# A change to a kernel

A Trainium2 kernel in raw Bass for eight cores. Each change is traced through the code before it is run; then its result is given, and at the end why.

## The inputs

From the reference program:

~~~python
D_MODEL = 1024
BATCH = 4
SEQ = 4096
DEPTH = 1
DEC_BATCH = 16
DEC_SEQ = 16
PAST_LEN = 2048
CHUNK = 64
D_MIX = D_MODEL
D_POOL = D_MIX // 2
D_CONV = D_MIX - D_POOL
POOL_WINDOWS = (2, 4, 8, 16)
N_POOL_GROUPS = len(POOL_WINDOWS)
POOL_GROUP = D_POOL // N_POOL_GROUPS
POOL_STATE = max(POOL_WINDOWS) - 1
N_CONV_HEADS = 8
CONV_WIDTH = 3
CONV_STATE = CONV_WIDTH - 1
D_IN = D_POOL + 3 * D_CONV
N_MEM = 256
N_XHEADS = 4
XHEAD_DIM = D_MODEL // N_XHEADS
D_FF = 4 * D_MODEL
EPS = 1e-6
kernel_name = 'hybrid_pool_conv_stream_encoder_step'
def setup_inputs(seed: int = 0) -> dict:
    key = jax.random.key(seed)
    ks = iter(jax.random.split(key, 40))
    def nrm(shape, scale):
        return jax.random.normal(next(ks), shape, jnp.float32) * scale
    def gain(shape):
        return 1.0 + nrm(shape, 0.05)
    L = DEPTH
    return {
        'x_prompt': nrm((BATCH, SEQ, D_MODEL), 1.0),
        'x_sample': nrm((DEC_BATCH, DEC_SEQ, D_MODEL), 1.0),
        'state_pool': nrm((L, DEC_BATCH, POOL_STATE, D_POOL), 1.0),
        'state_conv': nrm((L, DEC_BATCH, CONV_STATE, D_CONV), 1.0),
        'cache_mem_k': nrm((L, DEC_BATCH, N_MEM, N_XHEADS, XHEAD_DIM), 1.0),
        'cache_mem_v': nrm((L, DEC_BATCH, N_MEM, N_XHEADS, XHEAD_DIM), 1.0),
        'mem_prompt': nrm((BATCH, N_MEM, D_MODEL), 1.0),
        'g_mix_pre': gain((L, D_MODEL)),
        'w_in': nrm((L, D_MODEL, D_IN), D_MODEL ** -0.5),
        'w_pool': nrm((L, N_POOL_GROUPS, POOL_GROUP, POOL_GROUP), POOL_GROUP ** -0.5),
        'pool_scale': 0.5 + nrm((L, D_POOL), 0.1),
        'w_conv': nrm((L, CONV_WIDTH, D_CONV), CONV_WIDTH ** -0.5),
        'g_pool_out': gain((L, D_POOL)),
        'g_conv_out': gain((L, D_CONV)),
        'w_out': nrm((L, D_MIX, D_MODEL), D_MIX ** -0.5),
        'g_mix_post': gain((L, D_MODEL)),
        'g_mem': gain((L, D_MODEL)),
        'w_k': nrm((L, D_MODEL, N_XHEADS, XHEAD_DIM), D_MODEL ** -0.5),
        'w_v': nrm((L, D_MODEL, N_XHEADS, XHEAD_DIM), D_MODEL ** -0.5),
        'g_x_pre': gain((L, D_MODEL)),
        'w_q': nrm((L, D_MODEL, N_XHEADS, XHEAD_DIM), D_MODEL ** -0.5),
        'w_co': nrm((L, N_XHEADS, XHEAD_DIM, D_MODEL), D_MODEL ** -0.5),
        'g_x_post': gain((L, D_MODEL)),
        'g_ff_pre': gain((L, D_MODEL)),
        'w_up': nrm((L, D_MODEL, D_FF), D_MODEL ** -0.5),
        'w_down': nrm((L, D_FF, D_MODEL), D_FF ** -0.5),
        'g_ff_post': gain((L, D_MODEL)),
    }
~~~

## The kernel

This version passes the check below. Parts that the changes do not touch are left out, as marked.

~~~python
import numpy as np
import concourse.bass as bass
import concourse.mybir as mybir
from concourse.bass_utils import run_bass_kernel_spmd
F32 = mybir.dt.float32
BF16 = mybir.dt.bfloat16
AF = mybir.ActivationFunctionType
ALU = mybir.AluOpType
_ESZ = {F32: 4, BF16: 2, mybir.dt.int32: 4, mybir.dt.uint8: 1}
def _esz(dt):
    return _ESZ[dt]
def ap_rects(ap):
    t = ap.tensor
    name = t.name
    esz = _esz(ap.dtype)
    a = list(ap.ap)
    off = int(ap.offset)
    space = str(t.space)
    if "DRAM" in space.upper() or "HBM" in space.upper():
        lo = off
        hi = off
        for st, cnt in a:
# ... lines 23 to 32 left out
        c0 = off % rowlen
# ... lines 34 to 39 left out
    c0 = off % rowlen
# ... lines 41 to 71 left out
def _ov(r, q):
    return r[0] < q[1] and q[0] < r[1] and r[2] < q[3] and q[2] < r[3]
def _covers(big, small):
    return big[0] <= small[0] and big[1] >= small[1] and big[2] <= small[2] and big[3] >= small[3]
class Op:
    __slots__ = ("eng", "idx", "fn", "is_dma", "deps", "needs_signal", "sigval",
                 "sem", "semval", "name")
    def __init__(self, eng, fn, is_dma, name):
        self.eng = eng
        self.fn = fn
        self.is_dma = is_dma
        self.deps = {}
        self.needs_signal = False
        self.sigval = None
        self.sem = None
        self.semval = None
        self.name = name
# ... lines 89 to 106 left out
    def __init__(self, rect, writer, readers):
        self.rect = rect
        self.writer = writer
        self.readers = readers
class Prog:
    ENGS = ["pe", "act", "dve", "pool", "sp"]
    def __init__(self, nc, n_dma_sems=None):
        self.nc = nc
        self.ops = {e: [] for e in self.ENGS}
        self.state = {}
        self.n_dma_sems = n_dma_sems or {"sp": 20, "pool": 10, "act": 6}
        self.dma_rr = {e: 0 for e in self.ENGS}
        self.dma_last = {}
    def add(self, eng, fn, reads=(), writes=(), dma=False, name=""):
        op = Op(eng, fn, dma, name)
        op.idx = len(self.ops[eng])
        self.ops[eng].append(op)
        rkey = ("dma", id(op)) if dma else eng
        for ap in reads:
            tn, rects = ap_rects(ap)
            recs = self.state.setdefault(tn, [])
            for rect in rects:
                for rec in recs:
                    if _ov(rec.rect, rect):
                        if rec.writer is not None and rec.writer is not op:
                            op.deps.setdefault(rec.writer, "raw")
                            if op.deps[rec.writer] != "raw":
                                op.deps[rec.writer] = "raw"
                        rec.readers = [q for q in rec.readers if q[0] != rkey or not _covers(rect, q[1])]
                        rec.readers.append((rkey, rect, op))
        for ap in writes:
            tn, rects = ap_rects(ap)
            recs = self.state.setdefault(tn, [])
            for rect in rects:
                keep = []
                for rec in recs:
                    if _ov(rec.rect, rect):
                        if rec.writer is not None and rec.writer is not op:
                            op.deps.setdefault(rec.writer, "war")
                        for _, rr, rd in rec.readers:
                            if rd is not op and _ov(rr, rect):
                                op.deps.setdefault(rd, "war")
                        for piece in _minus(rec.rect, rect):
                            keep.append(Rec(piece, rec.writer, [q for q in rec.readers if _ov(q[1], piece)]))
                        continue
                    keep.append(rec)
                keep.append(Rec(rect, op, []))
                recs[:] = keep
        if dma:
            n = self.n_dma_sems[eng]
            slot = self.dma_rr[eng] % n
            self.dma_rr[eng] += 1
            prev = self.dma_last.get((eng, slot))
            op.sem = (eng, slot)
            op.semval = 16 if prev is None else prev.semval + 16
            if prev is not None:
                op.deps.setdefault(prev, "war")
            self.dma_last[(eng, slot)] = op
        return op
    def emit(self, final_wait_eng="sp"):
# ... lines 167 to 191 left out
        for e in ("pe", "act", "dve", "pool"):
            esem[e] = stack.enter_context(nc.semaphore("s_" + e))
        dsem = {}
        for e, n in self.n_dma_sems.items():
            for s in range(n):
                if (e, s) in self.dma_last:
                    dsem[(e, s)] = stack.enter_context(nc.semaphore("d_%s_%d" % (e, s)))
# ... lines 199 to 229 left out
            def _(eng):
                run("pe", eng)
            @block.scalar
            def _(eng):
                run("act", eng)
            @block.vector
            def _(eng):
                run("dve", eng)
            @block.gpsimd
            def _(eng):
                run("pool", eng)
            @block.sync
            def _(eng):
                run("sp", eng)
        stack.close()
    def stats(self):
        return {e: len(self.ops[e]) for e in self.ENGS}
NCORES = 8
D = 1024
TP = 2048
EPS = 1e-6
RING = 6
XH = 16
NB = 8
XW = 16 + NB * 128 + 32
MW = NB * 128 + 32
UW = 16 + NB * 128 + 64
VW = 2 + NB * 128 + 36
U_TILES = [[(0, 272), (272, 528), (528, 784), (784, 1072)], [(16, 528), (528, 1040)]]
A_TILES = [[(14, 368), (368, 720), (720, 1072)], [(16, 528), (528, 1040)]]
P_TILES = [[(0, 528), (528, 1072)], [(16, 528), (528, 1040)]]
P_AT = [(12, 16), (4, 8)]
MAP_AT = [[[(1, 8), (1, 9), (1, 10), (1, 11)], [(2, 3), (2, 5), (2, 7), (2, 9)], [(2, 11), (3, 0), (3, 2), (3, 4)]],
          [[(1, 4), (1, 5), (1, 6), (1, 7)], [(2, 2), (2, 3), (2, 4), (2, 5)]]]
F_TILES = [[(16, 368), (368, 720), (720, 1072)], [(16, 528), (528, 1040)]]
Q_TILES = [F_TILES[0], [(16, 400), (400, 784), (784, 1040)]]
SMP = "s"
# ... lines 267 to 279 left out
def build_program():
    nc = bass.Bass("TRN2", target_bir_lowering=False)
    P = Prog(nc, n_dma_sems={"sp": 24, "pool": 12, "act": 2})
    def din(name, shape, dt=F32):
        return nc.dram_tensor(name, list(shape), dt, kind="ExternalInput")
    def dout(name, shape, dt=F32):
        return nc.dram_tensor(name, list(shape), dt, kind="ExternalOutput")
# ... lines 287 to 301 left out
    kvsc = nc.dram_tensor("kvsc", [128, 2048], BF16, kind="Internal")
    vwsc = nc.dram_tensor("vwsc", [2, 128, 4096], BF16, kind="Internal")
    def sb(name, shape, dt=F32):
        return nc.alloc_sbuf_tensor(name, list(shape), dt)
    X = sb("X", [128, (NB + 1) * D])
    stg = sb("stg", [128, 2 * D])
    xT = sb("xT", [128, 8 * XW], BF16)
    mg = sb("mg", [128, 9216], BF16)
    un = sb("un", [128, 16896])
    ring = [sb("ring%d" % i, [128, 4096], BF16) for i in range(RING)]
    gp = sb("gp", [128, D])
    xsb = sb("xsb", [128, 2 * D], BF16)
    idf = sb("idf", [128, 128]); idb = sb("idb", [128, 128], BF16)
# ... lines 315 to 319 left out
    st = sb("st", [128, 16 * 8]); ast = sb("ast", [128, 11 * 12])
    psel = sb("psel", [128, 544])
    hu = sb("hu", [128, 64]); hv = sb("hv", [128, 8])
    psum = nc.alloc_psum_tensor("psum", [128, 4096], F32)
    psumb = psum.bitcast(BF16)
    unb = un.bitcast(BF16)
    mgf = mg.bitcast(F32)
    stgb = stg.bitcast(BF16)
    xsbf = xsb.bitcast(F32)
    def uf(off, n):
        return un[:, off // 4: off // 4 + n]
    def ub(off, n):
        return unb[:, off // 2: off // 2 + n]
# ... lines 333 to 336 left out
    def pick(ids):
        i = min(ids, key=lambda k: lru[k])
        lru_n[0] += 1
        lru[i] = lru_n[0]
        return i
    def bank():
        i = pick(bset[0])
        return psum[:, i * 512:(i + 1) * 512]
    def tbank():
        i = pick(tset[0])
        return psum[:, i * 512:(i + 1) * 512], psumb[:, i * 1024:(i + 1) * 1024]
    def pair():
        i = min((0, 2, 4), key=lambda k: max(lru[k], lru[k + 1]))
        lru_n[0] += 1
        lru[i] = lru[i + 1] = lru_n[0]
        return psum[:, i * 512:(i + 2) * 512]
    def mm(out, lhsT, rhs, start, stop):
        P.add("pe", lambda e: e.matmul(out, lhsT=lhsT, rhs=rhs, start=start, stop=stop),
              reads=[lhsT, rhs], writes=[out])
    def tr(out, in_, idn):
        P.add("pe", lambda e: e.transpose(out=out, in_=in_, identity=idn), reads=[in_, idn], writes=[out])
    def act(out, in_, func, scale=1.0, bias=None, accum=None):
        rd = [in_]
        wr = [out]
        kw = {}
        if bias is not None:
            kw["bias"] = bias
            rd.append(bias)
        if not isinstance(scale, float):
            rd.append(scale)
        if accum is not None:
            kw["accum_out"] = accum
            wr.append(accum)
        P.add("act", lambda e: e.activation(out=out, in_=in_, func=func, scale=scale, **kw), reads=rd, writes=wr)
    def tt(out, in0, in1, op):
        P.add("dve", lambda e: e.tensor_tensor(out=out, in0=in0, in1=in1, op=op), reads=[in0, in1], writes=[out])
    def ts(out, in0, s1, op0):
        rd = [in0] + ([] if isinstance(s1, float) else [s1])
        P.add("dve", lambda e: e.tensor_scalar(out=out, in0=in0, scalar1=s1, scalar2=None, op0=op0),
              reads=rd, writes=[out])
    def stt(out, in0, scalar, in1, op0, op1):
        rd = [in0, in1] + ([] if isinstance(scalar, float) else [scalar])
        P.add("dve", lambda e: e.scalar_tensor_tensor(out=out, in0=in0, scalar=scalar, in1=in1, op0=op0, op1=op1),
              reads=rd, writes=[out])
    def vcopy(out, in_):
        P.add("dve", lambda e: e.tensor_copy(out=out, in_=in_), reads=[in_], writes=[out])
    def vrecip(out, in_):
        P.add("dve", lambda e: e.reciprocal(out=out, in_=in_), reads=[in_], writes=[out])
    def vnegmax(out, in_):
        P.add("dve", lambda e: e.tensor_reduce(out=out, in_=in_, axis=mybir.AxisListType.X, op=ALU.max, negate=True),
              reads=[in_], writes=[out])
    def vmemset(ap, v):
        P.add("dve", lambda e: e.memset(ap, v), writes=[ap])
    def dma(q, out, in_, rd=True, wr=True):
        P.add(q, lambda e: e.dma_start(out=out, in_=in_), reads=[in_] if rd else [], writes=[out] if wr else [],
              dma=True)
    now = [0]
    inside = [False]
    order = [0]
    due = []
    def later(n, fn):
        order[0] += 1
        due.append((now[0] + n + (0 if inside[0] else 1), order[0], fn))
    def tick():
        now[0] += 1
        inside[0] = True
        while True:
            ready = [d for d in due if d[0] <= now[0]]
            if not ready:
                break
            d = min(ready, key=lambda r: r[0:2])
            due.remove(d)
            d[2]()
        inside[0] = False
    def drain():
        while due:
            tick()
    seq = _blocks()
    class Stream:
        def __init__(self):
            self.issued = 0
            self.pos = 0
            self.avail = list(range(RING))
            self.slot_of = {}
            self.held = []
        def view(self, i):
            return ring[self.slot_of[i]][:, :].rearrange("p (kc n) -> p kc n", kc=8)
        def load_first(self):
            wn, r, c = seq[0]
            self.slot_of[0] = self.avail.pop(0)
            dst = self.view(0)
            for k in range(2):
                src = wd[wn][r * 1024 + k * 512:r * 1024 + (k + 1) * 512, c * 512:(c + 1) * 512].rearrange(
                    "(kc p) n -> p kc n", p=128)
                d = dst[:, k * 4:(k + 1) * 4, :]
                P.add("pool", lambda e, src=src, d=d: e.dma_start(out=d, in_=src), reads=[halo] if k == 0 else [],
                      writes=[d], dma=True)
            self.issued = 1
            return dst[:, 0:4, :]
        def load(self, after=None):
            while self.issued < len(seq) and self.avail:
                wn, r, c = seq[self.issued]
                self.slot_of[self.issued] = self.avail.pop(0)
                if wn == "vw":
                    dma("pool", ring[self.slot_of[self.issued]][:, :], vwsc[c])
                    self.issued += 1
                    continue
                src = wd[wn][r * 1024:(r + 1) * 1024, c * 512:(c + 1) * 512].rearrange("(kc p) n -> p kc n", p=128)
                dst = self.view(self.issued)
                P.add("pool", lambda e, src=src, dst=dst: e.dma_start(out=dst, in_=src),
                      reads=[] if after is None else [after], writes=[dst], dma=True)
                self.issued += 1
        def next(self):
            i = self.pos
            self.pos += 1
            self.held.append(i)
            return self.view(i)
        def keep(self, k=0):
            return self.slot_of[self.held.pop(k)]
        def give(self, slot):
            self.avail.append(slot)
            self.load()
        def free(self, k=0):
            i = self.held.pop(k)
            self.avail.append(self.slot_of[i])
            self.load()
    stream = Stream()
    def rows(blk):
        return 32 if blk == SMP else 128
    def xcol(blk):
        return 16 + NB * 128 if blk == SMP else 16 + 128 * blk
    def Xs(blk):
        k = NB if blk == SMP else blk
        return X[0:rows(blk), k * D:(k + 1) * D]
    def stat(k, j, r):
        return st[0:r, k * 8 + j:k * 8 + j + 1]
    def skey(blk):
        return NB if blk == SMP else blk
    def rstd(ss, t, o, n):
        act(t, ss, AF.Ln, scale=1.0 / n, bias=epsb[0:t.shape[0], 0:1])
        act(o, t, AF.Exp, scale=-0.5)
    xs_rr = [0]
    def pre_a(Xap, r, key, on_act=False, xs=None, junk=None):
        if xs is None:
            k = xs_rr[0] % 2
            xs_rr[0] += 1
            xs = xsb[0:r, k * D:(k + 1) * D]
        act(xs if junk is None else junk, Xap, AF.Square, accum=stat(key, 3, r))
        rstd(stat(key, 3, r), stat(key, 4, r), stat(key, 5, r), D)
        if on_act:
            act(xs, Xap, AF.Copy, scale=stat(key, 5, r))
        else:
            ts(xs, Xap, stat(key, 5, r), ALU.mult)
        return xs
    def turn_rows(xs, r):
        tb = tbank()[1]
        for c in range(8):
            tr(tb[:, c * 128:c * 128 + r], xs[:, c * 128:(c + 1) * 128], idb[0:r, 0:r])
        return tb
    def pre_b(xs, r, gi, dst3):
        gain_out(turn_rows(xs, r), r, gi, dst3)
    def gain_out(tb, r, gi, dst3):
        src = tb.rearrange("p (c t) -> p c t", c=8)[:, :, 0:r]
        gb = gcs[:, gi * 8:(gi + 1) * 8].unsqueeze(2).to_broadcast([128, 8, r])
        tt(dst3, src, gb, ALU.mult)
    xT3 = xT[:, :].rearrange("p (c t) -> p c t", c=8)
    mg3 = mg[:, 0:8 * MW].rearrange("p (c t) -> p c t", c=8)
    def proj(w, jj, lo, hi):
        out = bank()[:, 0:hi - lo]
        for kc in range(8):
            mm(out, w[:, kc, jj * 128:(jj + 1) * 128], xT3[:, kc, lo:hi], kc == 0, kc == 7)
        return out
    WCO = lambda k, cc: pvt[:, 4 + k * 4 + cc: 5 + k * 4 + cc]
    GCO = lambda cc: pvt[:, 20 + cc:21 + cc]
    def load_gp(n):
        dma("sp", gp[:, :], gd[n][0:1, :].broadcast_to([128, D]), rd=False)
    U_OFF = 0
    V_OFF = 4 * UW * 4
    P_OFF = V_OFF + 4 * VW * 4
    S_OFF = P_OFF + 4 * MW * 2
    SW = [592, 528]
    sA_OFF = S_OFF
    sB_OFF = [sA_OFF + 16 * w for w in SW]
    SQ_OFF = [sB_OFF[g] + 12 * SW[g] for g in range(2)]
    RF_OFF = [o + 3072 for o in SQ_OFF]
# ... lines 522 to 525 left out
    US = lambda g, lo, hi: U3[:, g, 16 + NB * 128:UW].rearrange("p (b c) -> p b c", b=2)[:, :, lo:hi]
    VS = lambda g, lo, hi: V3[:, g, 2 + NB * 128:VW].rearrange("p (b c) -> p b c", b=2)[:, :, lo:hi]
    PEND = 16 + NB * 128
    def b2(ap):
        return ap.rearrange("p (b c) -> p b c", b=2)
    def ev_u(g, ps, lo, hi, on_dve):
        h1 = min(hi, PEND)
        if on_dve:
            vcopy(U3[:, g, lo:h1], ps[:, 0:h1 - lo])
        else:
            act(U3[:, g, lo:h1], ps[:, 0:h1 - lo], AF.Copy)
        if hi > PEND:
            act(US(g, 16, 32), b2(ps[:, PEND - lo:hi - lo]), AF.Copy)
    def ev_C(cc, ps, lo, hi):
        l1 = max(lo, 14)
        h1 = min(hi, PEND)
        act(V3[:, cc, l1 - 14:h1 - 14], ps[:, l1 - lo:h1 - lo], AF.Copy)
        if hi > PEND:
            act(VS(cc, 2, 18), b2(ps[:, PEND - lo:hi - lo]), AF.Copy)
    def ev_h(cc, ps, lo, hi):
        l1 = max(lo, 14)
        h1 = min(hi, PEND)
        v = V3[:, cc, l1 - 14:h1 - 14]
        tt(v, ps[:, l1 - lo:h1 - lo], v, ALU.mult)
        if hi > PEND:
            v = VS(cc, 2, 18)
            tt(v, b2(ps[:, PEND - lo:hi - lo]), v, ALU.mult)
    def pool_ops(grp, lo, hi):
        l1 = max(lo, 16)
        h1 = UW if hi > PEND else hi
        W = h1 - l1 + 16
# ... lines 557 to 562 left out
        def fin(g):
            w = 2 << g
            if grp == 0 and lo == 0:
                tt(cur[g][:, 16:32], cur[g][:, 16:32], invcs[:, g * 16:(g + 1) * 16], ALU.mult)
            stt(PL3[:, g, l1 - 16:p1 - 16], cur[g][:, 16:16 + n], 1.0 / w, U3[:, g, l1:p1], ALU.mult, ALU.subtract)
            if hi > PEND:
                cs = b2(cur[g][:, 16 + n:W])[:, :, 16:32]
                stt(b2(PL3[:, g, NB * 128:MW]), cs, 1.0 / w, US(g, 16, 32), ALU.mult, ALU.subtract)
        return [lambda: tt(sA[:, :, 1:W], u[:, :, 1:W], u[:, :, 0:W - 1], ALU.add),
                lambda: fin(0),
                lambda: tt(sB[:, :, 3:W], sA[:, 1:4, 3:W], sA[:, 1:4, 1:W - 2], ALU.add),
                lambda: fin(1),
                lambda: tt(sA[:, 2:4, 7:W], sB[:, 1:3, 7:W], sB[:, 1:3, 3:W - 4], ALU.add),
                lambda: fin(2),
                lambda: tt(sB[:, 2, 15:W], sA[:, 3, 15:W], sA[:, 3, 7:W - 8], ALU.add),
                lambda: fin(3)]
    nrm_rr = [0]
    rf_rr = [0]
    def norm_fin(grp, sq, n, wmat, cnt, src, scal, dst):
        k = nrm_rr[0] % 2
        o2 = tbank()[0][:, 0:n]
        mm(o2, wmat[:, :], sq, True, True)
        if wmat is ones:
            rf = xsbf[:, 512 * (rf_rr[0] % 2):512 * (rf_rr[0] % 2) + n]
            rf_rr[0] += 1
        else:
            rf = uf(RF_OFF[grp] + 2048 * k, n)
            nrm_rr[0] += 1
        act(rf, o2, AF.Ln, scale=1.0 / cnt, bias=epsb[:, 0:1])
        act(rf, rf, AF.Exp, scale=-0.5)
        later(1, lambda: stt(dst, src, scal, rf, ALU.mult, ALU.mult))
    sq_rr = [0]
    map_rr = [0]
    def sq_slot(grp, n, in_map=False):
        if in_map:
            k = map_rr[0] % 4
            map_rr[0] += 1
            return stgb[:, 512 * k:512 * k + n]
        k = sq_rr[0] % 3
        sq_rr[0] += 1
        return ub(SQ_OFF[grp] + 1024 * k, n)
    def pool_map(grp, g, lo, hi):
        l1 = max(lo, 16) - 16
        h1 = hi - 16
        n = h1 - l1
        out = bank()[:, 0:n]
        mm(out, wpool[:, g * 128:(g + 1) * 128], PL3[:, g, l1:h1], True, True)
        sq = sq_slot(grp, n, True)
        act(sq, out, AF.Square, scale=pvt[:, g:g + 1])
        later(1, lambda: norm_fin(grp, sq, n, ones, 128, out, psg[:, g:g + 1], mg3[:, g, l1:h1]))
    def conv_a(grp, cc):
        act(Z3[:, cc, 0:NB * 128], V3[:, cc, 0:NB * 128], AF.Copy, scale=WCO(0, cc))
        if grp == 0:
            act(b2(Z3[:, cc, NB * 128:MW]), VS(cc, 0, 16), AF.Copy, scale=WCO(0, cc))
    def conv_b(grp, cc, k):
        z = Z3[:, cc, 0:NB * 128]
        stt(z, V3[:, cc, k:k + NB * 128], WCO(k, cc), z, ALU.mult, ALU.add)
        if grp == 0:
            z = b2(Z3[:, cc, NB * 128:MW])
            stt(z, VS(cc, k, k + 16), WCO(k, cc), z, ALU.mult, ALU.add)
    def mix_B(grp, w, cc, lo, hi):
        lo = max(lo, 16)
        n = hi - lo
        ps = proj(w, cc, lo, hi)
        y = Z3[:, cc, lo - 16:hi - 16]
        tt(y, ps, y, ALU.mult)
        sq = sq_slot(grp, n)
        act(sq, y, AF.Square)
        later(2, lambda: norm_fin(grp, sq, n, bd64, 64, y, GCO(cc), mg3[:, 4 + cc, lo - 16:hi - 16]))
    def state_out(grp, src, n, dst):
        ms = stg[0:n, D:D + 512]
        tb = tbank()[0]
        for g in range(4):
            tr(tb[0:n, g * 128:(g + 1) * 128], src(g), idf[:, :])
        vcopy(ms, tb[0:n, :])
        dma("sp", dst, ms, wr=False)
    USs = U3[:, :, 16 + NB * 128:UW].rearrange("p g (b c) -> p g b c", b=2)
    VSs = V3[:, :, 2 + NB * 128:VW].rearrange("p g (b c) -> p g b c", b=2)
    def phase_units(grp, ph):
        nt = len(A_TILES[grp])
        if ph == 0:
            return [(jj, tile) for tile in U_TILES[grp] for jj in range(4)]
        if ph == 1:
            return [(jj, A_TILES[grp][t]) for t in range(nt) for jj in range(4)]
        if ph == 2:
            return [(jj, A_TILES[grp][t]) for jj in range(4) for t in range(nt)]
        if nt == 2:
            return [(jj, A_TILES[grp][t]) for t in range(nt) for jj in range(4)]
        return [(j2 + jj, A_TILES[grp][t]) for j2 in (0, 2) for t in range(nt) for jj in range(2)]
    def stage_A(grp, fill):
        tiles = A_TILES[grp]
        poolq = []
        convq = []
        conv_done = [0] * 4
        maps = {}
# ... lines 658 to 660 left out
        def pool_some(n):
            for _ in range(n):
                if poolq:
                    poolq.pop(0)[1]()
        def conv_some():
            if convq:
                cc, k = convq.pop(0)
                conv_b(grp, cc, k)
                conv_done[cc] += 1
        def conv_start(cc):
            conv_a(grp, cc)
            convq.extend([(cc, 1), (cc, 2)])
        n_all = 0
        for ph in range(4):
            w = stream.next()
            units = phase_units(grp, ph)
            for n, (jj, (lo, hi)) in enumerate(units):
# ... lines 678 to 680 left out
                if ph == 0:
                    ev_u(jj, proj(w, jj, lo, hi), lo, hi, grp == 0 and n in (5, 7, 9, 11))
                elif ph == 1:
                    ev_C(jj, proj(w, jj, lo, hi), lo, hi)
                elif ph == 2:
                    ev_h(jj, proj(w, jj, lo, hi), lo, hi)
                    if (lo, hi) == tiles[-1]:
                        later(1, lambda jj=jj: conv_start(jj))
                else:
                    while conv_done[jj] < 2:
# ... lines 691 to 700 left out
                if grp == 1 or ph == 3 or n % 2 == 1:
                    conv_some()
                if ph == 3 and n == 3:
                    if grp == 0:
                        vt = mgf[:, 4352:4368]
                        vcopy(hv[:, :].rearrange("p (g c) -> p g c", g=4), V3[:, :, NB * 128:NB * 128 + 2])
                        vcopy(vt.rearrange("p (g b c) -> p g b c", g=4, b=2), VSs[:, :, :, 16:18])
                        later(3, lambda vt=vt: state_out(grp, lambda g: vt[:, g * 4:(g + 1) * 4], 4, o_conv_s[:, :]))
                    else:
                        later(3, lambda: state_out(grp, lambda g: V3[:, g, NB * 128:NB * 128 + 2], 2, o_conv_p[:, :]))
                n_all += 1
            if ph == 1:
                while poolq:
                    pool_some(1)
                vcopy(hu[:, :].rearrange("p (g c) -> p g c", g=4), U3[:, :, PEND - 16:PEND])
                if grp == 0:
                    ut = mgf[:, 4224:4352]
                    vcopy(ut.rearrange("p (g b c) -> p g b c", g=4, b=2), USs[:, :, :, 16:32])
                    later(3, lambda ut=ut: state_out(grp, lambda g: ut[:, g * 32:(g + 1) * 32], 32, o_pool_s[:, :]))
                else:
                    later(3, lambda: state_out(grp, lambda g: hu[:, g * 16:(g + 1) * 16], 16, o_pool_p[:, :]))
            stream.free()
        assert not convq and not poolq
    o_rr = [0]
    aq = []
    def weave():
        if aq:
            attn_half(*aq.pop(0))
    def from_mg(blk, kc):
        c0 = xcol(blk) - 16
        return mg3[:, kc, c0:c0 + rows(blk)]
    def from_p(blk, kc):
        if blk == SMP:
            return mgs3[:, kc, :]
        return PT3[blk // 4][:, kc, (blk % 4) * 128:(blk % 4 + 1) * 128]
    def out_block(blk, ws, gi, lhs):
        r = rows(blk)
        c0 = xcol(blk) - 16
        ps = pair()[0:r, :]
        key = skey(blk)
        for h in range(2):
            for kc in range(8):
                mm(ps[:, h * 512:(h + 1) * 512], lhs(blk, kc), ws[h][:, kc, :], kc == 0, kc == 7)
            if h == 0:
                weave()
                tick()
        k = o_rr[0] % 2
        o_rr[0] += 1
        O = stg[0:r, k * D:(k + 1) * D]
        junk = stgb[0:r, k * 2 * D:k * 2 * D + D]
        act(junk, ps, AF.Square, accum=stat(key, 0, r))
        rstd(stat(key, 0, r), stat(key, 1, r), stat(key, 2, r), D)
        stt(O, ps, stat(key, 2, r), gp[0:r, :], ALU.mult, ALU.mult)
        xb = Xs(blk)
        P.add("pool", lambda e: e.tensor_tensor(out=xb, in0=xb, in1=O, op=ALU.add), reads=[xb, O], writes=[xb])
        def p2():
            xs = pre_a(xb, r, key, False, None, junk)
            later(4, lambda: pre_b(xs, r, gi, xT3[:, :, c0 + 16:c0 + 16 + r]))
        later(2, p2)
        weave()
        tick()
    Q_OFF = 0
    PT_OFF = 16896
    PB_OFF = PT_OFF + 16384
    KVP_OFF = PB_OFF + 4096
    KVS_OFF = KVP_OFF + 8192
    MT_OFF = 63488
    qT3 = ub(Q_OFF, 8 * MW).rearrange("p (c t) -> p c t", c=8)
    kT_p = ub(KVP_OFF, 2048)
    kvn = [mg[:, 6144:8192], ub(KVP_OFF + 4096, 2048)]
    vT = mg[:, 4096:6144]
    mgs3 = mg[:, 8448:8704].rearrange("p (c t) -> p c t", c=8)
    kT_s = [ub(KVS_OFF + 4096 * b, 2048) for b in range(2)]
    vS_s = [ub(KVS_OFF + 8192 + 4096 * b, 2048) for b in range(2)]
    ckb = [ub(PT_OFF + 4096 * b, 2048) for b in range(2)]
    KVO = [mgf[:, 0:1024], mgf[:, 1024:2048]]
    mT3 = ub(MT_OFF, 2048).rearrange("p (c t) -> p c t", c=8)
    PT3 = [ub(PT_OFF + 8192 * k, 4096).rearrange("p (c t) -> p c t", c=8) for k in range(2)]
    def q_unit(w, half, jj, lo, hi):
        ps = proj(w, jj, lo, hi)
        act(qT3[:, half * 4 + jj, lo - 16:hi - 16], ps, AF.Copy, scale=0.0625)
    p_rr = [0]
    attn_done = set()
    in_co = [0]
    PTS3 = ub(61952, 256).rearrange("p (c t) -> p c t", c=8)
    def attn_half(key, hp):
# ... lines 787 to 798 left out
            for e2 in range(2):
                j = (hp * 2 + hd) * 2 + e2
                mm(bk[:, hd * 256:(hd + 1) * 256], qT3[:, j, qc:qc + r], kT[:, j * 256:(j + 1) * 256],
                   e2 == 0, e2 == 1)
        vnegmax(nm, bk.rearrange("p (h m) -> p h m", h=2))
        k = p_rr[0] % 4
        p_rr[0] += 1
        pb = ub(PB_OFF + 1024 * k, 512)[0:r, :]
        def s2():
            for h in range(2):
                act(pb[:, h * 256:(h + 1) * 256], bk[:, h * 256:(h + 1) * 256], AF.Exp,
                    bias=nm[:, h:h + 1], accum=den[:, h:h + 1])
            def s3():
                vrecip(rd, den)
                for h in range(2):
                    ph = pb[:, h * 256:(h + 1) * 256]
                    ts(ph, ph, rd[:, h:h + 1], ALU.mult)
                def s4():
                    tb = tbank()[1]
                    for c in range(4):
                        tr(tb[:, c * r:(c + 1) * r], pb[:, c * 128:(c + 1) * 128], idb[0:r, 0:r])
                    vcopy(dst, tb[:, 0:4 * r].rearrange("p (c t) -> p c t", c=4))
                    later(1, lambda: attn_done.add((key, hp)))
                later(1 + in_co[0], s4)
            later(1, s3)
        later(1, s2)
    def pv_sample():
        for s in range(2):
            out = bank()[:, 0:128]
            for j in range(8):
                for mc in range(2):
                    mm(out[:, j * 16:(j + 1) * 16], vS_s[s][:, mc * D + j * 128:mc * D + (j + 1) * 128],
                       PTS3[:, (j // 2) * 2 + mc, 16 * s:16 * s + 16], mc == 0, mc == 1)
            vcopy(mgs3[:, :, 16 * s:16 * s + 16], out.rearrange("p (j t) -> p j t", j=8))
    def ck_unit(i):
        b, mc = i // 2, i % 2
        tb = tbank()[1]
        for j in range(8):
            tr(tb[:, j * 128:(j + 1) * 128], ckb[b][:, mc * D + j * 128:mc * D + (j + 1) * 128], idb[:, :])
        vcopy(kT_s[b].rearrange("p (j m) -> p j m", j=8)[:, :, mc * 128:(mc + 1) * 128],
              tb.rearrange("p (j m) -> p j m", j=8))
    def kv_phase(i, after):
        dstT = (kT_p, vT)[i].rearrange("p (j m) -> p j m", j=8)
        nat = kvn[i]
        n = 0
        for half in range(2):
            w = stream.next()
            for mc in range(2):
                out = bank()
                for kc in range(8):
                    mm(out, mT3[:, kc, mc * 128:(mc + 1) * 128], w[:, kc, :], kc == 0, kc == 7)
                c = mc * D + half * 512
                if mc == 0:
                    vo = KVO[i][:, half * 512:(half + 1) * 512]
                    act(vo, out, AF.Copy)
                    vcopy(nat[:, c:c + 512], vo)
                else:
                    act(nat[:, c:c + 512], out, AF.Copy)
                def turn(half=half, mc=mc, c=c):
                    tb = tbank()[1]
                    for jj in range(4):
                        tr(tb[:, jj * 128:(jj + 1) * 128], nat[:, c + jj * 128:c + (jj + 1) * 128], idb[:, :])
                    vcopy(dstT[:, half * 4:half * 4 + 4, mc * 128:(mc + 1) * 128],
                          tb[:, 0:512].rearrange("p (j m) -> p j m", j=4))
                later(2, turn)
                after(n)
                n += 1
# ... lines 866 to 868 left out
    def vw_phase(wco, vw):
        for hd in range(4):
            for mc in range(2):
                c = hd * 2 + mc
                for h in range(2):
                    out = bank()
                    for e in range(2):
                        j = hd * 2 + e
                        mm(out, vT[:, j * 256 + mc * 128:j * 256 + (mc + 1) * 128], wco[h][:, j, :], e == 0, e == 1)
                    dst = vw[h][:, c, :]
                    if h == 1 and mc == 1:
                        vcopy(dst, out)
                    else:
# ... lines 882 to 884 left out
    def stage_attn(grp):
        tiles = Q_TILES[grp]
        ws = [stream.next(), stream.next()]
        attn_done.clear()
        in_co[0] = 0
        for t, (lo, hi) in enumerate(tiles):
            blks = [b for b in range(NB) if lo < 16 + (b + 1) * 128 <= hi]
            if hi > PEND:
                blks += [NB, NB + 1]
            for hp in range(2):
                for jj in range(4):
                    q_unit(ws[hp], hp, jj, lo, hi)
                    if grp == 0 and t == 0:
                        mem_step(hp * 4 + jj)
                    weave()
                    tick()
                if grp == 1 or t > 0:
                    aq.extend((b, hp) for b in blks)
            if grp == 0 and t == 0:
                kv_phase(0, ck_unit)
                later(2, lambda blks=blks: aq.extend((b, hp) for hp in range(2) for b in blks))
                later(3, lambda: dma("sp", kvsc[:, :], kT_p))
        if grp == 0:
            kept = [stream.keep(), stream.keep()]
# ... lines 909 to 919 left out
        else:
            stream.free()
            stream.free()
            vw = [stream.next(), stream.next()]
        in_co[0] = 1
        for i, b in enumerate((0, 1, 2, SMP, 3, 4, 5, 6, 7) if grp == 0 else range(NB)):
            if grp == 0 and i == 1:
                pv_sample()
            for hp in range(2):
# ... lines 929 to 941 left out
    def up_unit(w, c, jj, lo, hi):
        ps = proj(w, jj, lo, hi)
        h = hid3[:, c * 4 + jj, lo - 16:hi - 16]
        act(h, ps, AF.Relu)
        tt(h, h, h, ALU.mult)
    def stage_up(grp):
        tiles = F_TILES[grp]
        nt = len(tiles)
        w0, w1 = stream.next(), stream.next()
        order = [(c, t) for c in (0, 1) for t in range(nt - 1)] + [(c, nt - 1) for c in (0, 1)]
        for c, t in order:
            for jj in range(4):
                up_unit((w0, w1)[c], c, jj, *tiles[t])
# ... lines 955 to 957 left out
        for c in range(2, 8):
# ... lines 959 to 963 left out
            stream.free()
    def obuf(blk):
        k = skey(blk)
        return mgf[0:rows(blk), k * 512:(k + 1) * 512]
    def stage_down(grp, hook):
        bset[0], tset[0] = list(range(7)), [7]
# ... lines 970 to 973 left out
        for h in range(2):
            ws = [stream.next() for _ in range(4)]
            for si, sub in enumerate(subs):
                bks = {b: bank() for b in sub}
                for q in range(4):
                    for b in sub:
                        r = rows(b)
                        c0 = xcol(b) - 16
                        if b == SMP:
                            for kc in range(8):
                                j = kc % 4
                                mm(bks[b][32 * j:32 * j + 32, :], hid3[:, q * 8 + kc, c0:c0 + r], ws[q][:, kc, :],
                                   q == 0 and kc < 4, q == 3 and kc >= 4)
                            if q == 3:
                                act(smx, bks[b], AF.Copy)
                                later(1, lambda h=h: smp_sum(grp, h))
                        else:
                            for kc in range(8):
                                mm(bks[b], hid3[:, q * 8 + kc, c0:c0 + r], ws[q][:, kc, :],
                                   q == 0 and kc == 0, q == 3 and kc == 7)
                            if q == 3:
                                down_evac(grp, h, b, bks[b])
                        hook(h, n)
                        n += 1
                        tick()
                    if si == 1:
                        stream.free()
        bset[0], tset[0] = list(range(6)), [6, 7]
    smx = psel[:, 32:544]
    def smp_sum(grp, h):
        out = bank()[0:32, :]
        mm(out, psel[:, 0:32], smx, True, True)
        down_evac(grp, h, SMP, out)
    def down_evac(grp, h, b, ps):
        r = rows(b)
        key = skey(b)
        if h == 0:
            O = obuf(b)
            act(O, ps, AF.Square, accum=stat(key, 6, r))
            act(stat(key, 6, r), stat(key, 6, r), AF.Identity, scale=1.0 / D, bias=epsb[0:r, 0:1])
            tt(O, ps, gp[0:r, 0:512], ALU.mult)
            return
        k = o_rr[0] % 2
        o_rr[0] += 1
        O = stg[0:r, k * D:k * D + 512]
        act(O, ps, AF.Square, accum=stat(key, 7, r))
        act(stat(key, 1, r), stat(key, 7, r), AF.Ln, scale=1.0 / D, bias=stat(key, 6, r))
        act(stat(key, 2, r), stat(key, 1, r), AF.Exp, scale=-0.5)
        tt(O, ps, gp[0:r, 512:1024], ALU.mult)
        xb = Xs(b)
        def fin():
            stt(xb[:, 0:512], obuf(b), stat(key, 2, r), xb[:, 0:512], ALU.mult, ALU.add)
            r0 = 0 if b == SMP else (grp * NB + b) * 128
            last = grp == 1 and b == NB - 1
            if last:
                dma("act", yp[r0:r0 + 128, 0:512], xb[:, 0:512], wr=False)
            stt(xb[:, 512:1024], O, stat(key, 2, r), xb[:, 512:1024], ALU.mult, ALU.add)
            if b == SMP:
                dma("sp", ysm[:, :], xb, wr=False)
            elif last:
                dma("sp", yp[r0:r0 + 128, 512:1024], xb[:, 512:1024], wr=False)
            else:
                dma("sp", yp[r0:r0 + 128, :], xb, wr=False)
        fin()
    def xrow(grp, b):
        r0 = (grp * NB + b) * 128
        return xp[r0:r0 + 128, :]
    halo = stg[0:16, 0:D]
    memx = [uf(PT_OFF + 8192, 1024), uf(PT_OFF + 12288, 1024)]
    xs_pro = [ub(P_OFF + 2048 * i, 1024) for i in range(4)]
    xs_mem = [ub(KVP_OFF + 2048 * i, 1024) for i in range(2)]
    stT = mgf[0:32, 0:512]
    scT = mgf[0:4, 512:1024]
    dma("sp", halo, xh[:, :], rd=False)
    first = stream.load_first()
    dma("sp", Xs(0), xrow(0, 0), rd=False)
    dma("sp", idf[:, :], ident[:, :], rd=False)
    dma("sp", gcs[:, :], gcol[:, :], rd=False)
    dma("sp", Xs(1), xrow(0, 1), rd=False)
    P.add("sp", lambda e: e.dma_start(out=Xs(2), in_=xrow(0, 2)), reads=[first], writes=[Xs(2)], dma=True)
    for b in (3, 4):
        dma("sp", Xs(b), xrow(0, b), rd=False)
# ... lines 1056 to 1059 left out
    dma("sp", Xs(SMP), xsm[:, :], rd=False)
    P.add("pool", lambda e: e.dma_start(out=wpool[:, :].rearrange("p (g d) -> p g d", g=4),
                                        in_=w_pool.rearrange("g c d -> c g d")),
          reads=[Xs(3)], writes=[wpool[:, :]], dma=True)
    stream.load(after=Xs(4))
    vmemset(epsb[:, :], EPS)
# ... lines 1066 to 1074 left out
    vcopy(idb[:, :], idf[:, :])
    tt(psel[:, 0:32], idf[:, 0:32], idf[:, 32:64], ALU.add)
    tt(psel[:, 0:32], psel[:, 0:32], idf[:, 64:96], ALU.add)
    tt(psel[:, 0:32], psel[:, 0:32], idf[:, 96:128], ALU.add)
    pre_q = [(halo, 16, 9, 0, xT3[:, :, 0:16])]
    for b in (0, 1, 2, 3, 4, 5, 6, 7, SMP):
        pre_q.append((Xs(b), rows(b), skey(b), 0, xT3[:, :, xcol(b):xcol(b) + rows(b)]))
    pre_xs = [xs_pro[k % 4][0:q[1], :] for k, q in enumerate(pre_q)]
    pre_tb = {}
    def c_a(k):
        xap, r, key, gi, dst = pre_q[k]
        act(pre_xs[k], xap, AF.Square, accum=stat(key, 3, r))
        rstd(stat(key, 3, r), stat(key, 4, r), stat(key, 5, r), D)
    def c_s(k):
        xap, r, key, gi, dst = pre_q[k]
        ts(pre_xs[k], xap, stat(key, 5, r), ALU.mult)
    def c_t(k):
        pre_tb[k] = turn_rows(pre_xs[k], pre_q[k][1])
    def c_g(k):
        xap, r, key, gi, dst = pre_q[k]
        gain_out(pre_tb.pop(k), r, gi, dst)
    warm = ub(S_OFF, 512)
    def c_w(n):
        out = bank()
        for _ in range(n):
            mm(out, ones[:, :], warm, True, True)
    def chain(text):
        for w in text.split():
            {"A": c_a, "S": c_s, "T": c_t, "G": c_g, "W": c_w}[w[0]](int(w[1:]))
    CHAIN = {0: "A3", 2: "A4", 3: "W8 S3 T3 G3 W8 S4 T4 G4 A5 A6 W4", 4: "A7", 5: "S5 T5 S6 G5 A8", 6: "T6 G6", 7: "S7 A9",
             8: "T7 S8 G7", 9: "T8 G8", 10: "S9", 11: "W3 T9 G9 W2"}
    chain("W11 A0 A1 S0 T0 G0 W2 A2 S1 T1 G1 W7 S2 T2 G2 W5")
    def states_in():
        tb = tbank()[0]
        for g in range(4):
            tr(tb[:, g * 32:(g + 1) * 32], stT[:, g * 128:(g + 1) * 128], idf[0:32, 0:32])
            tr(tb[:, 128 + g * 4:132 + g * 4], scT[:, g * 128:(g + 1) * 128], idf[0:4, 0:4])
        vcopy(USs[:, :, :, 0:16], tb[:, 0:128].rearrange("p (g b c) -> p g b c", g=4, b=2))
        vcopy(VSs[:, :, :, 0:2], tb[:, 128:144].rearrange("p (g b c) -> p g b c", g=4, b=2))
    def fill0(phase, n, total):
        if phase == 0:
            chain(CHAIN.get(n, ""))
            if n == 13:
                states_in()
            elif n == 15:
                tt(psg[:, :], pvt[:, 0:4], pvt[:, 16:20], ALU.mult)
        elif phase == 2 and n == 0:
            load_gp("g_mix_post")
    def fill1(phase, n, total):
        if (phase, n) == (2, 0):
            for b in range(NB):
                dma("sp", Xs(b), xrow(1, b), rd=False)
    mem_xs = [None, None]
    def mem_step(u):
        if u in (1, 3):
            mem_xs[u // 2] = pre_a(memx[u // 2], 128, 10 + u // 2, False, xs_mem[u // 2])
        elif u in (5, 6):
            mc = u - 5
            pre_b(mem_xs[mc], 128, 3, mT3[:, :, mc * 128:(mc + 1) * 128])
    def hook0(h, n):
        if h:
            return
        if n == 0:
            for j in range(2):
                dma("sp", stg[:, j * D:(j + 1) * D], xrow(1, j), rd=False)
        j = n // 4
        if j < NB and n % 4 == 1:
            sl = stg[:, (j % 2) * D:(j % 2 + 1) * D]
            xs = pre_a(sl, 128, 12 + j % 2)
            if j + 2 < NB:
                dma("sp", sl, xrow(1, j + 2), rd=False)
            dst = xT3[:, :, xcol(j):xcol(j) + 128]
            P.add("sp", lambda e: e.dma_start(out=dst, in_=xs, transpose=True), reads=[xs], writes=[dst], dma=True)
            later(7, lambda: tt(dst, dst, gcs[:, 0:8].unsqueeze(2).to_broadcast([128, 8, 128]), ALU.mult))
    def cache_loads():
        for mc in range(2):
            dma("sp", memx[mc], mem[mc * 128:(mc + 1) * 128, :], rd=False)
        for b in range(2):
            P.add("pool", lambda e, b=b: e.dma_start(out=ckb[b].rearrange("p (mc n) -> p mc n", mc=2),
                                                     in_=ck[b].rearrange("(mc p) n -> p mc n", p=128)),
                  writes=[ckb[b]], dma=True)
            P.add("pool", lambda e, b=b: e.dma_start(out=vS_s[b].rearrange("p (mc n) -> p mc n", mc=2),
                                                     in_=cv[b].rearrange("(mc p) n -> p mc n", p=128)),
                  writes=[vS_s[b]], dma=True)
    for grp in range(2):
        if grp == 1:
# ... lines 1161 to 1163 left out
        stage_A(grp, fill0 if grp == 0 else fill1)
        later(5, cache_loads if grp == 0 else lambda: dma("sp", kT_p, kvsc[:, :]))
        ws = [stream.next(), stream.next()]
        for b in ([0, 1, 2, 3, SMP, 4, 5, 6, 7] if grp == 0 else range(NB)):
# ... lines 1168 to 1173 left out
        stage_up(grp)
        stage_down(grp, hook0 if grp == 0 else lambda h, n: None)
        if grp == 0:
            load_gp("g_mix_post")
# ... lines 1178 to 1181 left out
_CACHE = {}
def _get_program():
    if "nc" not in _CACHE:
        _CACHE["nc"], _CACHE["P"] = build_program()
    return _CACHE["nc"]
def kernel(x_prompt, x_sample, state_pool, state_conv, cache_mem_k, cache_mem_v, mem_prompt,
# ... lines 1188 to 1209 left out
    for c in range(NCORES):
# ... lines 1211 to 1224 left out
        d["invc"] = np.ascontiguousarray(np.broadcast_to(tab.reshape(1, 64), (128, 64)))
        in_maps.append(d)
    res = run_bass_kernel_spmd(nc, in_maps, core_ids=list(range(NCORES)))
    R = res.results
# ... lines 1229 to 1246 left out
~~~

## The check

Each version is built for the chip and then run in the instruction-level simulator with its race detector on. The run must end, and the outputs must be finite and agree with the reference within bounds. A version can fail by a data race, a semaphore race, a deadlock, NaN or inf, wrong values, a read of memory that it has not written, or a refusal by the build. The simulator fills memory that was never written with NaN and refuses most reads of bytes that still belong to an earlier tile.

## Change 1, to the kernel above

~~~diff
--- before.py
+++ after.py
@@ -394,9 +394,9 @@
     inside = [False]
     order = [0]
     due = []
-    def later(n, fn):
+    def later(n, fn, first=False):
         order[0] += 1
-        due.append((now[0] + n + (0 if inside[0] else 1), order[0], fn))
+        due.append((now[0] + n + (0 if inside[0] else 1), order[0] - (1 << 20 if first else 0), fn))
     def tick():
         now[0] += 1
         inside[0] = True
@@ -476,12 +476,12 @@
         act(t, ss, AF.Ln, scale=1.0 / n, bias=epsb[0:t.shape[0], 0:1])
         act(o, t, AF.Exp, scale=-0.5)
     xs_rr = [0]
-    def pre_a(Xap, r, key, on_act=False, xs=None, junk=None):
+    def pre_a(Xap, r, key, on_act=False, xs=None):
         if xs is None:
             k = xs_rr[0] % 2
             xs_rr[0] += 1
             xs = xsb[0:r, k * D:(k + 1) * D]
-        act(xs if junk is None else junk, Xap, AF.Square, accum=stat(key, 3, r))
+        act(xs, Xap, AF.Square, accum=stat(key, 3, r))
         rstd(stat(key, 3, r), stat(key, 4, r), stat(key, 5, r), D)
         if on_act:
             act(xs, Xap, AF.Copy, scale=stat(key, 5, r))
@@ -630,7 +630,7 @@
         act(sq, y, AF.Square)
         later(2, lambda: norm_fin(grp, sq, n, bd64, 64, y, GCO(cc), mg3[:, 4 + cc, lo - 16:hi - 16]))
     def state_out(grp, src, n, dst):
-        ms = stg[0:n, D:D + 512]
+        ms = psel[0:n, 32:544]
         tb = tbank()[0]
         for g in range(4):
             tr(tb[0:n, g * 128:(g + 1) * 128], src(g), idf[:, :])
@@ -744,18 +744,19 @@
             if h == 0:
                 weave()
                 tick()
+        par = o_rr[0] % 2 == 0 and blk != NB - 1
         k = o_rr[0] % 2
         o_rr[0] += 1
         O = stg[0:r, k * D:(k + 1) * D]
         junk = stgb[0:r, k * 2 * D:k * 2 * D + D]
         act(junk, ps, AF.Square, accum=stat(key, 0, r))
         rstd(stat(key, 0, r), stat(key, 1, r), stat(key, 2, r), D)
-        stt(O, ps, stat(key, 2, r), gp[0:r, :], ALU.mult, ALU.mult)
+        tt(O, ps, gp[0:r, :], ALU.mult)
         xb = Xs(blk)
-        P.add("pool", lambda e: e.tensor_tensor(out=xb, in0=xb, in1=O, op=ALU.add), reads=[xb, O], writes=[xb])
+        stt(xb, O, stat(key, 2, r), xb, ALU.mult, ALU.add)
         def p2():
-            xs = pre_a(xb, r, key, False, None, junk)
-            later(4, lambda: pre_b(xs, r, gi, xT3[:, :, c0 + 16:c0 + 16 + r]))
+            xs = pre_a(xb, r, key, par)
+            later(3, lambda: pre_b(xs, r, gi, xT3[:, :, c0 + 16:c0 + 16 + r]))
         later(2, p2)
         weave()
         tick()
@@ -820,7 +821,7 @@
                     vcopy(dst, tb[:, 0:4 * r].rearrange("p (c t) -> p c t", c=4))
                     later(1, lambda: attn_done.add((key, hp)))
                 later(1 + in_co[0], s4)
-            later(1, s3)
+            later(1, s3, in_co[0] > 0)
         later(1, s2)
     def pv_sample():
         for s in range(2):
@@ -1126,10 +1127,11 @@
                 dma("sp", Xs(b), xrow(1, b), rd=False)
     mem_xs = [None, None]
     def mem_step(u):
-        if u in (1, 3):
-            mem_xs[u // 2] = pre_a(memx[u // 2], 128, 10 + u // 2, False, xs_mem[u // 2])
-        elif u in (5, 6):
-            mc = u - 5
+        if u in (2, 4):
+            mc = u // 2 - 1
+            mem_xs[mc] = pre_a(memx[mc], 128, 10 + mc, False, xs_mem[mc])
+        elif u in (5, 7):
+            mc = (u - 5) // 2
             pre_b(mem_xs[mc], 128, 3, mT3[:, :, mc * 128:(mc + 1) * 128])
     def hook0(h, n):
         if h:
~~~

### Trace

1. The hunks, in order.
- `later` gains `first`, which subtracts 1<<20 from the order key. It touches only the host-side `due` list.
- `pre_a` loses `junk`; the Square output always goes to `xs`.
- `state_out` staging moves from `stg[0:n, D:D+512]` to `psel[0:n, 32:544]`.
- `out_block`: `par` is added. The scaled `stt(O, ps, ...)` becomes `tt(O, ps, gp)`. The Pool add becomes `stt(xb, O, stat, xb)` on DVE. `p2` passes `par`, and `pre_b` is delayed 3 ticks instead of 4.
- `attn_half`: `s3` is queued with `first` when `in_co[0] > 0`.
- `mem_step`: `pre_a` moves from u = 1, 3 to u = 2, 4, and `pre_b` from u = 5, 6 to u = 5, 7.

2. `later`. The expression parses as `order[0] - ((1 << 20) if first else 0)`. The key is `r[0:2]`, so the due tick still comes first; only entries of one tick are permuted. Two `s3` entries of one tick keep their mutual order. Can an `s3` run before its own `s2`? `s2` calls `later(1, s3, ...)` itself after tracing its two Exp ops, and the due tick is one higher. So `den` and `pb` are always traced as written before `vrecip(rd, den)` and the `ts` ops. Nothing breaks here.

3. `pb` has four slots, `k = p_rr[0] % 4`. With `in_co` = 1 and a half traced after tick n: `s2` runs at n+2, `s3` at n+3, `s4` at n+5. At one `weave` per tick, the half four later starts after tick n+4 and its `s2` writes the same slot at n+6, after `s4` has traced its transposes. Those ticks are the same before and after the change. The allocation of `ast` columns is in the left-out part of `attn_half`; within a tick only `s3` moves, and it consumes the `den` that its own `s2` filled. The callers' left-out loops in `stage_attn` are not guessed at.

4. `state_out`. `psel` is `[128, 544]`, so columns 32:544 are 512 wide and match `tb[0:n, :]`. Who else uses those bytes? `smx = psel[:, 32:544]` is written by `act(smx, bks[b], AF.Copy)` in `stage_down` and read by `smp_sum`. Columns 0:32 hold the selector and are disjoint. The four column-tile groups write rows 0..127 of `bks[SMP]`, so the Copy rewrites every row the state rows had occupied.
In group 0 there are two calls, n = 32 (pool) then n = 4 (conv). The first `dma("sp", dst, ms, wr=False)` registers a read of `ms`. The second `vcopy` registers a write, so `op.deps.setdefault(rd, "war")` makes it wait for that DMA. The Copy into `smx` gets the same edge against the last state DMA. Group 1's `vcopy` comes after group 0's `smp_sum` matmul read and is tied to it likewise. The staging is never read before its `vcopy`.

5. `out_block`, PSUM side. For blk 0: `ps` is a pair of banks; `act(junk, ps, AF.Square, ...)` reads it, then `tt(O, ps, gp)` reads it on DVE. Formerly the DVE op needed `stat(key, 2)`, which chained it behind the Square. That data edge is gone. Can ACT and DVE now read the same banks together? The Trainium skill's PSUM page says two engines on one bank and quadrant collide even when both only read.
Addresses: `junk = stgb[0:r, k*2*D : k*2*D+D]`. For k = 1 that is bytes 4096..6144 of `stg`; `O = stg[0:r, D:2D]` is bytes 4096..8192. They overlap, so `add` sees the Square as writer of part of `O` and records a dependence of the `tt` on it. The `tt` waits for the Square to complete, and so for its PSUM read. For k = 0 the bytes are 0..2048 inside 0..4096, the same. This rests on `stgb` and `stg` sharing a tracked name, which the partly left-out `ap_rects` decides; it carries an `esz` from the dtype, and `un`/`unb` lean on the same aliasing throughout. `down_evac` has the same pair with no alias, Square into `O` then `tt(O, ps, ...)`. The suspicion closes on that overlap.

6. `out_block`, DVE side. `tt` has one PSUM and one SBUF input, fp32, `[r, 1024]`. `stt(xb, O, stat, xb, mult, add)` is all SBUF, starting at partition 0, `[32, 1024]` for SMP and `[128, 1024]` otherwise; both tensor inputs and the scalar share the quadrant. Result: (ps·gp)·rstd + xb, equal to the former value up to rounding. `O` is a same-engine read after write. The Trainium skill's VectorE page says the DRAIN alone does not cover that, so a wait is needed: `add` records `rec.writer` as "raw", and `emit`, left out in part, turns it into one. `down_evac` leans on the same kind of edge, where `tt(O, ps, ...)` is followed by `stt(..., O, ...)` in `fin`. The rstd comes from ACT as a "raw" edge too.

7. Removing the Pool add. The Pool queue keeps its DMAs; its add had waited for `O` and formerly gave ordering to readers of `xb`. Each reader now finds the DVE `stt` as writer of `xb`. Edges run only from earlier-traced to later-traced ops, so no cycle arises from the printed lines.

8. `p2` and `xsb`. `pre_a` in `p2` takes `xsb` slot `xs_rr % 2`. Does block b+2 overwrite the slot before block b's transposes are traced? `later(2, p2)` outside a tick is due at now+3, which is the end tick of block b+1, call it T. `pre_b` is due at T+3, the middle tick of block b+3. `p2` of block b+2 runs no earlier than T+4. So `pre_b` is traced first: T+3 < T+4, a better margin than the former 4, which relied on order number. Extra ticks in the caller only widen the spacing.
The Square now writes `xs` itself, then the Copy or `ts` overwrites it; both are tracked, and `xb` is not touched. `par`: for blk 0 with an even `o_rr`, it is True and `act(xs, Xap, AF.Copy, scale=stat(key, 5, r))` runs; an AP scale with Copy is the form `conv_a` issues. `blk != NB - 1` with "s" is simply True. `par` is a local of each call, so closures do not share it.

9. `xsb` also serves `norm_fin` as `xsbf`. The last group 0 map is at phase 3, unit 4; `norm_fin` follows one tick later and its `stt` another, long before the first `pre_a` of an out block, with unit 11 still to come. No `rf` is lost.

10. `pre_b` one tick earlier writes `xT3` columns sooner. In the first `out_block` pass `stage_A`'s projections are all traced; in the second the `q_unit` loops are. Later readers only gain.

11. `mem_step`. u = 2 gives mc 0, u = 4 gives mc 1, u = 5 gives mc 0, u = 7 gives mc 1. Both `mem_xs` entries are set before use. `mT3[:, :, 128:256]` is written at u = 7, and `kv_phase(0, ck_unit)` is called after the loop, so its matmuls see both halves. `xs_mem` lies at bytes 37376..41472, where `kT_p` lives; `kT_p` is first written by `turn`, two or more ticks into `kv_phase`, after both transposes. `memx` shares bytes with `PT3[1]`, but the first `aq.extend` in group 0 comes after `kv_phase`.

12. Weighing. No fault was found. The riskiest new access is the DVE read of `ps` beside the ACT Square, closed by the `junk`/`O` overlap that forces the wait. Next is the shared `psel` staging, closed by the "war" edges. What remains is the unseen parts of `emit` and `ap_rects`. The forecast is that the version passes.

Verdict before the run: it passes the check (chance of passing: 90 in 100).

### Result

The version passed the check. It also gave the right result on a Trainium2 chip.

## Why change 1 passed

A near version failed with a data race:

~~~text
PsumBankConflict: PSUM bank conflict (core 0): DVE READ(psum) and the earlier Activation READ(psum) both use PSUM bank 2, partitions 0-31, and nothing orders them: the earlier instruction is Activation instruction #141 and engine DVE is only synchronized with Activation instructions through #138.
Prior Instruction I-5994 : ACT Activation out=[dt.bfloat16@psel_set+64:[[1088, 128], [1, 1024]], dt.float32@st_set:[[128, 128], [1, 1]]] in=[dt.float32@psum_set+1024:[[4096, 128], [1, 1024]], 0, 1, 0] func=ActivationFunctionType.Square  update:S[s_act]++1
[cut]
~~~

From that version to this one (the hunks that bear on the fault; 6 others are left out):

~~~diff
--- before.py
+++ after.py
@@ -734,5 +734,4 @@
             return mgs3[:, kc, :]
         return PT3[blk // 4][:, kc, (blk % 4) * 128:(blk % 4 + 1) * 128]
-    void = psel.bitcast(BF16)[:, 64:64 + D]
     def out_block(blk, ws, gi, lhs):
         r = rows(blk)
@@ -746,9 +745,9 @@
                 weave()
                 tick()
-        par = o_rr[0] % 2 == 0
+        par = o_rr[0] % 2 == 0 and blk != NB - 1
         k = o_rr[0] % 2
         o_rr[0] += 1
         O = stg[0:r, k * D:(k + 1) * D]
-        junk = void[0:r, :]
+        junk = stgb[0:r, k * 2 * D:k * 2 * D + D]
         act(junk, ps, AF.Square, accum=stat(key, 0, r))
         rstd(stat(key, 0, r), stat(key, 1, r), stat(key, 2, r), D)
@@ -1012,5 +1011,5 @@
         if h == 0:
             O = obuf(b)
-            act(O if grp == 0 else void[0:r, 0:512], ps, AF.Square, accum=stat(key, 6, r))
+            act(O, ps, AF.Square, accum=stat(key, 6, r))
             act(stat(key, 6, r), stat(key, 6, r), AF.Identity, scale=1.0 / D, bias=epsb[0:r, 0:1])
             tt(O, ps, gp[0:r, 0:512], ALU.mult)
@@ -1019,5 +1018,5 @@
         o_rr[0] += 1
         O = stg[0:r, k * D:k * D + 512]
-        act(O if grp == 0 else void[0:r, 512:1024], ps, AF.Square, accum=stat(key, 7, r))
+        act(O, ps, AF.Square, accum=stat(key, 7, r))
         act(stat(key, 1, r), stat(key, 7, r), AF.Ln, scale=1.0 / D, bias=stat(key, 6, r))
         act(stat(key, 2, r), stat(key, 1, r), AF.Exp, scale=-0.5)
~~~

The change replaces `stt(O, ps, stat(key, 2, r), ...)` with `tt(O, ps, gp[0:r, :], ALU.mult)`. The rstd operand had chained the DVE read of `ps` behind the ACT Square. Without it, some other edge must keep the two engines' reads of the same PSUM banks apart. The PSUM page says VectorE and ScalarE reads of one bank and quadrant collide, reads against reads included.

What keeps it right is `junk = stgb[0:r, k * 2 * D:k * 2 * D + D]`. It covers bytes 0..2048 of `stg` for k = 0 and 4096..6144 for k = 1, inside `O` at 0..4096 and 4096..8192. `Prog.add` therefore gives the `tt` a dependence on the Square, the earlier writer of part of `O`.

The near version wrote the Square to `junk = void[0:r, :]`. The message shows that op: output `psel_set+64`, 1024 bf16 elements, which is `void`, and input `psum_set+1024`, which starts at bank 2 and spans two banks. The accumulator carries no offset, which fits block 0. The DVE side is cut and is likely the `tt`; DVE was synchronized only through #138, while the Square is #141. `down_evac` with `void` drops the same overlap for `grp` 1; not run to that point. The passing version writes `O` there.

The trace in hindsight. The forecast was right. Step 5 decided it: it saw that the rstd edge was gone, asked about the ACT and DVE reads of one bank, and closed it by the byte overlap of `junk` and `O`. The near version, without that overlap, fails on a DVE read against this Square's read of one bank.

Recounted: the `stg` bytes in step 5, the ticks T+3 and T+4 in step 8, and 37376..41472 in step 11 all hold.

Steps 3, 5 and 6 leaned on left-out parts of `stage_attn`, `ap_rects` and `emit`. The pass settles for this program that the `stgb`/`stg` aliasing is tracked and that the recorded dependences become sufficient waits.

To carry over. When a VectorE read of PSUM loses the operand that chained it behind a ScalarE read of the same bank, look for another edge between the two, such as overlapping output bytes. Moving a scratch output to its own buffer can remove that edge.
